# A change to a kernel

A Trainium2 kernel in Tile. Each change is traced through the code before it is run; then its result is given, and at the end why.

## The inputs

From the reference program:

~~~python
D_MODEL = 1024
BATCH = 1
SEQ = 256
DEPTH = 2
HEAD_DIM = 64
ROPE_THETA = 10000.0
SWA_HEADS = 16
SWA_KV_HEADS = 4
SWA_WINDOW = 128
SWA_BLOCK = 128
SWA_Q = SWA_HEADS * HEAD_DIM
SWA_KV = SWA_KV_HEADS * HEAD_DIM
SWA_IN = SWA_Q + 2 * SWA_KV
NSA_HEADS = 16
NSA_KV_HEADS = 4
CMP_LEN = 32
CMP_STRIDE = 16
CMP_HIDDEN = 256
SEL_BLOCK = 64
SEL_TOPN = 16
NSA_WINDOW = 512
NSA_QCHUNK = 32
SEL_FORCE = 1e4
NSA_Q = NSA_HEADS * HEAD_DIM
NSA_KV = NSA_KV_HEADS * HEAD_DIM
NSA_IN = NSA_Q + 6 * NSA_KV + 3 * NSA_HEADS
D_FF = 3584
N_EXPERTS = 8
TOP_K = 2
DN_ALPHA = (2 * DEPTH) ** 0.25
DN_BETA = (8 * DEPTH) ** -0.25
LN_EPS = 1e-5
NEG_INF = -1e30
N_EVEN = (DEPTH + 1) // 2
N_ODD = DEPTH // 2
kernel_name = 'hybrid_swa_sink_nsa_moe_deepnorm'
~~~

The reference program's inputs, by name, type and shape:

~~~text
x: float32 [1, 256, 1024]
a_w_in: float32 [1, 1024, 1536]
a_w_out: float32 [1, 1024, 1024]
a_sinks: float32 [1, 16]
b_w_in: float32 [1, 1024, 2608]
b_w_out: float32 [1, 1024, 1024]
b_cmp_pos_k: float32 [1, 32, 64]
b_cmp_pos_v: float32 [1, 32, 64]
b_cmp_k_w1: float32 [1, 2048, 256]
b_cmp_k_w2: float32 [1, 256, 64]
b_cmp_v_w1: float32 [1, 2048, 256]
b_cmp_v_w2: float32 [1, 256, 64]
ffn_w_gate: float32 [1, 1024, 3584]
ffn_w_up: float32 [1, 1024, 3584]
ffn_w_down: float32 [1, 3584, 1024]
moe_router: float32 [1, 1024, 8]
moe_w_gate: float32 [1, 8, 1024, 3584]
moe_w_up: float32 [1, 8, 1024, 3584]
moe_w_down: float32 [1, 8, 3584, 1024]
ln_gain: float32 [2, 2, 1024]
ln_bias: float32 [2, 2, 1024]
~~~

## The kernel

This version passes the check below. Parts that the changes do not touch are left out, as marked.

~~~python
from contextlib import ExitStack
import numpy as np
import concourse.bass as bass
import concourse.tile as tile
from concourse import mybir
from concourse._compat import with_exitstack
F32 = mybir.dt.float32
F32R = mybir.dt.float32r
BF16 = mybir.dt.bfloat16
I32 = mybir.dt.int32
AF = mybir.ActivationFunctionType
OP = mybir.AluOpType
AX = mybir.AxisListType
P = 128
S = 256
NT = S // P
D = 1024
KT = D // P
HD = 64
NH = 16
NKV = 4
G = NH // NKV
# ... lines 23 to 25 left out
NE = 8
CMP_LEN = 32
CMP_STRIDE = 16
NCMP = (S - CMP_LEN) // CMP_STRIDE + 1
CP = 16
CMP_HID = 256
SWA_IN = 1536
NSA_IN = 2608
SCALE = HD ** -0.5
ALPHA = 4 ** 0.25
EPS = 1e-5
# ... lines 37 to 43 stand in the diff
    inv = f32(1.0) / (f32(10000.0) ** (np.arange(0, HD, 2, dtype=f32) / f32(HD)))
# ... lines 45 to 57 stand in the diff
    c = np.arange(CP)[None, :]
    seen = ((CMP_STRIDE * c + CMP_LEN - 1 <= np.arange(S)[:, None]) & (c < NCMP)) * 1.0
    cmp_mask = np.stack([np.where(seen > 0, 0.0, NEG), seen], 1)
    fl = np.concatenate([eye, np.broadcast_to(j, (P, P)), np.broadcast_to(np.arange(NE)[None, :], (P, NE)),
                         np.full((P, 1), -0.5), (i // CP == np.arange(8)[None, :]) * 1.0], 1)
    return {"rope": rope.astype(f32), "cbf": bf.astype(bf16), "cf": fl.astype(f32),
            "cmask": cmp_mask.astype(f32)}
@with_exitstack
def trunk(ctx: ExitStack, tc: tile.TileContext, a, out, dbg=None):
    nc = tc.nc
    dbg = dbg or {}
    PE, ACT, DVE, POOL, SP = nc.tensor, nc.scalar, nc.vector, nc.gpsimd, nc.sync
    const = ctx.enter_context(tc.tile_pool(name="const", bufs=1))
    act = ctx.enter_context(tc.tile_pool(name="act", bufs=1))
    wts = ctx.enter_context(tc.tile_pool(name="wts", bufs=1))
# ... lines 73 to 123 stand in the diff
        return parts
    def mm3(ps, lhs, w, first, last):
        (xh, xl), (wh, wl) = lhs, w
        PE.matmul(ps, xh, wh, start=first, stop=False)
        PE.matmul(ps, xh, wl, start=False, stop=False)
        PE.matmul(ps, xl, wh, start=False, stop=last)
    def gemm(ps, T, part, k0, kt, cols=slice(None)):
        wh, wl = part
        for k in range(wh.shape[1]):
            mm3(ps, (T[0][:, k0 + k, :], T[1][:, k0 + k, :]), (wh[:, k, cols], wl[:, k, cols]),
                k0 + k == 0, k0 + k == kt - 1)
    def new_T():
        return tuple(act.tile([P, KT, P], F32R, name=n, tag=n, bufs=2) for n in ("Th", "Tl"))
    def transposed(src):
        T = new_T()
        for h in range(2):
            ps = bank().rearrange("p (k t) -> p k t", k=4)
            for k in range(4):
                PE.transpose(ps[:, k, :], src[:, (4 * h + k) * P:(4 * h + k + 1) * P], ident)
            split(T[0][:, 4 * h:4 * h + 4, :], T[1][:, 4 * h:4 * h + 4, :], ps)
        return T
    class Lazy(dict):
        def __init__(self, make):
            super().__init__()
            self.make = make
# ... lines 149 to 174 stand in the diff
            gens = [g for g in gens if next(g, gens) is not gens]
    def together_gen(*gens):
        gens = list(gens)
        while gens:
            gens = [g for g in gens if next(g, gens) is not gens]
            yield
    def run(*gens):
        for g in gens:
            yield from g
    class Norm:
        def __init__(self, xs, i, j):
            self.xs = xs
            self.at = i, j
            self.pre = [act.tile([P, D], F32, name="x", tag="x", bufs=4) for _ in range(NT)]
            self.st = [act.tile([P, 2, 6], F32, name="st", bufs=2) for _ in range(NT)]
        def load(self, gain, bias):
            i, j = self.at
            self.gain, self.bias = gain, bias
# ... lines 193 to 199 stand in the diff
            s = slice(h * 512, (h + 1) * 512)
            DVE.scalar_tensor_tensor(self.pre[t][:, s], self.xs[t][:, s], ALPHA, ps, op0=OP.mult, op1=OP.add)
            self.stats(t, h)
        def stats(self, t, h):
            DVE.bn_stats(self.st[t][:, h, :], self.pre[t][:, h * 512:(h + 1) * 512])
        def apply(self, t):
            mv = act.tile([P, 4], F32, name="mv", bufs=2)
            DVE.bn_aggr(mv[:, 0:2], self.st[t])
            DVE.tensor_scalar_add(mv[:, 2:3], mv[:, 1:2], EPS)
            POOL.tensor_tensor(mv[:, 3:4], mv[:, 2:3], mhalf, op=OP.pow)
            for h in range(2):
                s = slice(h * 512, (h + 1) * 512)
# ... lines 212 to 234 stand in the diff
        DVE.tensor_tensor(A, A, B, op=OP.add)
        return A
    def four_T(src):
        pb = bank().rearrange("p (k t) -> p k t", k=4)
# ... lines 239 to 251 stand in the diff
        k = rotate(pool, ps, t, NKV)
        kd = pool.tile([P, 2, NKV, 2, HD], F32R, name="kd", tag="p", bufs=PB)
# ... lines 254 to 273 stand in the diff
        def add(j):
# ... lines 275 to 281 stand in the diff
                    j == 0, j == KT - 1)
# ... lines 283 to 297 stand in the diff
    def plan_swiglu(w):
        back = None
        for wg, wu, wd in w:
            for c in range(NFC):
                f = slice(c * FC, (c + 1) * FC)
                plan(wg[:, f])
                plan(wu[:, f])
                if back is not None:
                    plan(back)
                back = wd[f, :]
# ... lines 308 to 316 left out
    plan(w1s[1], False)
    plan(wb[:, KW + 280:KW + 560])
    plan(w1s[2], False)
    plan(w1s[3], False)
    for c in (0, 512):
        plan(wb[:, c:c + 512])
    for h in range(2):
        plan(wo[:, h * 512:(h + 1) * 512])
# ... lines 325 to 330 stand in the diff
    SP.dma_start(nsink[:, 0, :], a["a_sinks"].to_broadcast([P, NH]))
    DVE.tensor_scalar_mul(nsink[:, 1, :], nsink[:, 0, :], -1.0)
    with tc.tile_pool(name="swa", bufs=1) as pool:
        PT, PB = 6, 6
        kT = pool.tile([P, 2, NKV, S], F32R, name="kT")
        v = pool.tile([P, NT, NKV, HD], F32, name="v")
        qT = [pool.tile([P, NH, P], F32R, name=f"qT{t}") for t in range(NT)]
        def keys_values(ps, t):
            ps = ps.rearrange("p (h d) -> p h d", d=HD)
            ts = slice(t * P, (t + 1) * P)
            ACT.activation(v[:, t], ps[:, NKV:, :], AF.Copy)
            yield from keys(pool, kT[:, 0, :, ts], kT[:, 1, :, ts], ps[:, :NKV, :], t)
# ... lines 343 to 350 stand in the diff
                      skip_group_check=True)
            for i in range(2):
# ... lines 353 to 366 stand in the diff
                DVE.tensor_scalar(p[:, i, :], p[:, i, :], mx[:, 5, i:i + 1], None, op0=OP.mult)
            yield
            pb = bank()[:, :2 * nk]
            for k in range(t + 1):
                for i in range(2):
# ... lines 372 to 378 stand in the diff
                for i in range(2):
                    n = 2 * k + i
                    PE.matmul(po[i * HD:(i + 1) * HD, :P], v[:, k, g, :], pt[:, n * P:(n + 1) * P],
# ... lines 382 to 396 stand in the diff
            if whole:
                parts = take(2)
                for t in range(n):
                    for i, part in enumerate(parts):
                        gemm(ps[t], Ts[t], part, i * KT // 2, KT)
            else:
                for i in range(2):
                    part, = take()
                    for t in range(n):
                        gemm(ps[t], Ts[t], part, i * KT // 2, KT)
        def down(c, hTs, ys, last, between=None):
            def add(t, i, part):
                for k in range(2):
                    for o in range(2):
                        mm3(ys[t][o], (hTs[t][0][:, 2 * i + k, :], hTs[t][1][:, 2 * i + k, :]),
                            (part[0][:, k, o * 512:(o + 1) * 512], part[1][:, k, o * 512:(o + 1) * 512]),
                            c == 0 and i + k == 0, c == NFC - 1 and i + k == 2)
            if last is None:
                for i in range(2):
                    part, = take()
                    for t in range(n):
                        add(t, i, part)
                    if i == 0 and between:
                        between()
            else:
                if between:
                    between()
                parts = take(2)
# ... lines 425 to 432 stand in the diff
            for c in range(NFC):
                gs = [bank() for _ in range(n)]
                gate_up(gs, Ts, c == 0)
                hs = []
                for t in range(n):
# ... lines 438 to 457 left out
                if ys is None:
                    ys = [[bank() for _ in range(2)] for _ in range(n)]
                follow(c)
                back = (lambda between=None, c=c, hTs=hTs, ys=ys, last=last:
                        down(c, hTs, ys, last if c == NFC - 1 else None, between))
# ... lines 463 to 481 stand in the diff
            ACT.dma_start(posn[:, k, :], a[pos][0].rearrange("(k s) d -> k (s d)", s=2))
        wk2 = pool.tile([P, 2, 2, HD], F32, name="wk2")
        wv2 = pool.tile([P, 2, HD], F32, name="wv2")
        for e in range(2):
            ACT.dma_start(wk2[:, :, e, :], a["b_cmp_k_w2"][0].rearrange("(k p) d -> p k d", p=P))
        ACT.dma_start(wv2, a["b_cmp_v_w2"][0].rearrange("(k p) d -> p k d", p=P))
        gate = pool.tile([P, NT, NH, 3], F32, name="gate")
        kT = pool.tile([P, 2, NKV, 2, S], F32R, name="kT")
        v = pool.tile([P, NT, 2, NKV, HD], F32, name="v")
        qT = [pool.tile([P, NH, P], F32R, name=f"qT{t}") for t in range(NT)]
        kcc = pool.tile([P, NKV, 2, CP], F32R, name="kcc")
        vcc = pool.tile([P, 2, 4, 2, HD], F32, name="vcc")
        cT = [pool.tile([P, NKV, S], F32, name="cT", tag="p", bufs=PB) for _ in range(2)]
        def blocks_in(ps, t):
            ps = ps.rearrange("p (h d) -> p h d", d=HD)
            ds = []
            for k in range(2):
                src = rotate(pool, ps[:, :NKV, :], t, NKV) if k == 0 else ps[:, NKV:, :]
                d = pool.tile([P, NKV, 2, HD], F32, name="d", tag="pt", bufs=PT)
                ACT.activation(d, twice(src), AF.Copy)
                ds.append(d)
            yield
            for k in range(2):
                (ACT.copy if k else DVE.tensor_copy)(cT[k][:, :, t * P:(t + 1) * P], four_T(ds[k]))
        def compress():
# ... lines 507 to 514 left out
                X = pool.tile([P, CMP_LEN // 2, NKV, CP], F32, name="X", tag="p", bufs=PB)
# ... lines 516 to 559 left out
            pb = bank().rearrange("p (u d) -> p u d", d=HD)
# ... lines 561 to 568 left out
        def selected(ps, t):
            ps = ps.rearrange("p (h d) -> p h d", d=HD)
            ts = slice(t * P, (t + 1) * P)
            ACT.activation(v[:, t, 0], ps[:, NKV:, :], AF.Copy)
            yield from keys(pool, kT[:, 0, :, 0, ts], kT[:, 1, :, 0, ts], ps[:, :NKV, :], t)
        def window(ps, t):
            ts = slice(t * P, (t + 1) * P)
            ACT.activation(v[:, t, 1].rearrange("p g d -> p (g d)")[:, :24], ps[:, 256:], AF.Copy)
            yield from keys(pool, kT[:, 0, :, 1, ts], kT[:, 1, :, 1, ts],
                            ps[:, :256].rearrange("p (h d) -> p h d", d=HD), t)
        def window_gates(ps, t):
            ACT.activation(v[:, t, 1].rearrange("p g d -> p (g d)")[:, 24:], ps[:, :232], AF.Copy)
            gt = gate[:, t].rearrange("p h b -> p (h b)")
            DVE.tensor_scalar_max(gt, ps[:, 232:], -80.0)
            ACT.activation(gt, gt, AF.Exp, scale=-1.0)
# ... lines 584 to 693 stand in the diff
    rt = moe.tile([P, KT, NE], F32, name="rt")
    rt2 = moe.tile([P, KT, 2, NE], F32R, name="rt2")
    ACT.dma_start(rt, a["moe_router"][0].rearrange("(k p) e -> p k e", p=P))
# ... lines 697 to 707 stand in the diff
        DVE.tensor_tensor(lg[:, t, :], ps[:, :NE], low, op=OP.add)
    def b8(x):
        return x.unsqueeze(2).to_broadcast([P, NT, NE])
    io = iota8.unsqueeze(1).to_broadcast([P, NT, NE])
    top = moe.tile([P, 2, NT], F32, name="top")
    hot = moe.tile([P, 2, NT, NE], F32, name="hot")
    tmp = moe.tile([P, NT, NE], F32, name="tmp")
# ... lines 715 to 718 left out
        DVE.scalar_tensor_tensor(tmp, tmp, 100.0, io, op0=OP.mult, op1=OP.add)
        DVE.tensor_reduce(idx, tmp, axis=AX.X, op=OP.min)
# ... lines 721 to 730 left out
    ps = bank()
    slot = moe.tile([P, NT, NE], F32, name="slot")
# ... lines 733 to 738 left out
    ps = bank()
# ... lines 740 to 742 left out
    count = moe.tile([P, 1], I32, name="count")
# ... lines 744 to 754 left out
    DVE.tensor_tensor(gates, gates, tmp, op=OP.add)
    norm = Norm(xs, 1, 1)
    acc = norm.pre
    for t in range(NT):
        ACT.activation(acc[t], xs[t], AF.Copy, scale=ALPHA)
    norm.load(*(act.tile([P, D], F32, name="x", tag="x", bufs=4) for _ in range(2)))
    class Expert:
        def __init__(self, slot_e, gate_e):
            self.slot, self.gate = slot_e, gate_e
        def gather(self):
# ... lines 765 to 776 left out
            ps = bank()
            for t in range(NT):
                PE.transpose(ps[:, t * P:(t + 1) * P], pick[:, t, :].bitcast(F32), ident)
            self.back = moe.tile([P, NT, P], F32R, name="back", bufs=2)
            ACT.activation(self.back, ps[:, :NT * P].rearrange("p (t q) -> p t q", t=NT), AF.Copy)
            ps = bank()
            for t in range(NT):
# ... lines 784 to 799 stand in the diff
    def job(e):
        def follow(c):
            if c == NFC - 2 and e + 1 < len(experts):
                experts[e + 1].gather()
        return Lazy(lambda t: experts[e].T), follow, experts[e].combine
    swiglu(moe, [job(e) for e in range(len(experts))], 1, 2)
    if dbg.get("over", True):
        over = nc.values_load(count[0:1, :], min_val=0, max_val=S)
        with tc.If(over > CAP):
            DVE.tensor_scalar_add(slot, slot, -float(CAP))
            with tc.For_i(0, NE, 1) as e:
                own_e = moe.tile([P, 2, NT, 1], F32, name="own_e")
                DVE.tensor_copy(own_e[:, 0], slot[:, :, bass.ds(e, 1)])
# ... lines 813 to 820 stand in the diff
    for t in range(NT):
        for h in range(2):
            norm.stats(t, h)
        norm.apply(t)
        SP.dma_start(out[0, t * P:(t + 1) * P, :], acc[t])
# ... lines 826 to 843 left out
~~~

## The check

Each version is built for the chip and then run in the instruction-level simulator with its race detector on. The run must end, and the outputs must be finite and agree with the reference within bounds. A version can fail by a data race, a semaphore race, a deadlock, NaN or inf, wrong values, a read of memory that it has not written, or a refusal by the build. The simulator fills memory that was never written with NaN and refuses most reads of bytes that still belong to an earlier tile. Tile gives a tile its slot at its first write; tiles of one tag take their slots in the order in which the code first writes them, while other ready work may be reordered; a deadlock over slots is found when the kernel is built. The race detector takes semaphore waits and drains, with what follows from them, as order. Queue order serves between TensorE's matmuls and transposes, except in the row-tile case below; on another engine it does not order a compute instruction's write after an earlier compute instruction's read, whatever the distance. It also counts as data races, when nothing orders them, two engines on one PSUM bank and 32-partition quadrant, reads included; two matmuls from different row tiles of one tiling mode into one bank and quadrant; and two Pool instructions in which different Q7 cores both read or both write the same 16 partitions, the cores being counted from each operand's start partition. A wait on an engine's compute instruction covers its earlier compute instructions. Most reads of SBUF or PSUM bytes last written under another tensor's name are refused, padding included.

## Change 1, to the kernel above

~~~diff
--- before.py
+++ after.py
@@ -37,7 +37,9 @@
 NEG = -1e30
 CAP = 128
 RAW = 5
+LIVE = 3
 MORE = 4
+LAG = 3
 def constants():
     import ml_dtypes
     f32, bf16 = np.float32, ml_dtypes.bfloat16
@@ -45,13 +47,12 @@
     ang = np.arange(S, dtype=f32)[:, None] * inv[None, :].astype(f32)
     cos, sin = np.cos(ang).astype(f32), np.sin(ang).astype(f32)
     rope = np.stack([np.concatenate([cos, cos], 1), np.concatenate([-sin, sin], 1)], 1)
+    rope = np.concatenate([rope, rope * f32(SCALE)], 1)
     i, j = np.arange(P)[:, None], np.arange(P)[None, :]
     tri = np.where(j <= i, 0.0, NEG)
     upper = np.where(j > i, 0.0, NEG)
-    full = np.zeros((P, P))
     masks = np.stack([np.concatenate([tri] * 4, 1),
-                      np.concatenate([upper, tri] * 2, 1),
-                      np.concatenate([full, tri] * 2, 1)], 1)
+                      np.concatenate([upper, tri] * 2, 1)], 1)
     eye = np.eye(P)
     before = (i < j) * 1.0
     bf = np.concatenate([eye, before, np.ones((P, P)), masks.reshape(P, -1)], 1)
@@ -73,51 +74,58 @@
     psum = ctx.enter_context(tc.tile_pool(name="psum", bufs=8, space=bass.MemoryType.PSUM))
     def bank(dtype=F32):
         return psum.tile([P, 512], dtype, name="ps", tag="ps")
-    cbf = const.tile([P, 3 * P + 3 * 512], BF16, name="cbf")
+    cbf = const.tile([P, 3 * P + 2 * 512], BF16, name="cbf")
     cf = const.tile([P, 2 * P + NE + 9], F32, name="cf")
-    rope = const.tile([P, NT, 2, HD], F32, name="rope")
+    rope = const.tile([P, NT, 4, HD], F32, name="rope")
     cmask = const.tile([P, NT, 2, CP], F32, name="cmask")
     xs = [act.tile([P, D], F32, name="x", tag="x", bufs=4) for _ in range(NT)]
-    SP.dma_start(cf, a["cf"])
-    for t in range(NT):
-        SP.dma_start(xs[t], a["x"][0, t * P:(t + 1) * P, :])
+    SP.dma_start(cf[:, :P], a["cf"][:, :P])
+    SP.dma_start(xs[0], a["x"][0, :P, :])
     ident, iota, iota8, mhalf, own = (
         cf[:, :P], cf[:, P:2 * P], cf[:, 2 * P:2 * P + NE], cf[:, 2 * P + NE:2 * P + NE + 1], cf[:, 2 * P + NE + 1:])
     identb, before, ones = cbf[:, :P], cbf[:, P:2 * P], cbf[:, 2 * P:3 * P]
-    mask_tri, mask_band, mask_full = (cbf[:, 3 * P + 512 * k:3 * P + 512 * (k + 1)] for k in range(3))
+    mask_tri, mask_band = (cbf[:, 3 * P + 512 * k:3 * P + 512 * (k + 1)] for k in range(2))
     def split(hi, lo, src):
         ACT.activation(hi, src, AF.Copy)
         DVE.tensor_tensor(lo, src, hi.bitcast(F32), op=OP.subtract)
     PART = 2048
-    order, ready = [], []
-    state = {"fed": 0, "used": 0, "last": 0, "raws": 0, "more": None}
-    LIVE = 3
+    order, raws, ready = [], [], []
+    state = {"loaded": 0, "ahead": RAW, "more": None, "there": 0}
     def new_raw():
-        state["raws"] += 1
         pool, n = state["more"] or (None, 0)
-        if state["raws"] % (RAW + n) < n:
-            return pool.tile([P, PART], F32, name="more", tag="more", bufs=n)
-        return wts.tile([P, PART], F32, name="raw", tag="raw", bufs=RAW)
-    def plan(src, exact=True):
+        if state["there"] < n:
+            state["there"] += 1
+            return pool.tile([P, PART], F32, name="more", tag="more", bufs=n), 1
+        return wts.tile([P, PART], F32, name="raw", tag="raw", bufs=RAW), 0
+    def plan(src, exact=True, part=PART):
         kt, cols = src.shape[0] // P, src.shape[1]
-        n = max(i for i in range(1, PART // cols + 1) if kt % i == 0)
+        n = max(i for i in range(1, part // cols + 1) if kt % i == 0)
         for k0 in range(0, kt, n):
             order.append((src[k0 * P:(k0 + n) * P, :], n, cols, exact))
+    def load():
+        while state["loaded"] < len(order) and len(raws) < state["ahead"]:
+            src, n, cols, exact = order[state["loaded"]]
+            state["loaded"] += 1
+            raw, there = new_raw()
+            raw = raw[:, :n * cols].rearrange("p (k f) -> p k f", k=n)
+            SP.dma_start(raw, src.rearrange("(k p) f -> p k f", p=P))
+            raws.append((raw, exact, there))
     def feed():
-        src, n, cols, exact = order[state["fed"]]
-        state["fed"] += 1
-        raw = new_raw()[:, :n * cols]
-        SP.dma_start(raw.rearrange("p (k f) -> p k f", k=n), src.rearrange("(k p) f -> p k f", p=P))
-        if not exact:
-            ready.append((raw.rearrange("p (k f) -> p k f", k=n),))
-            return
-        hi, lo = (wts.tile([P, PART], F32R, name=x, tag=x, bufs=LIVE)[:, :n * cols] for x in ("hi", "lo"))
-        split(hi, lo, raw)
-        ready.append(tuple(v.rearrange("p (k f) -> p k f", k=n) for v in (hi, lo)))
-    def take(count=1):
-        state["used"] += state["last"]
-        state["last"] = count
-        while state["fed"] < min(len(order), max(state["used"] + LIVE, state["used"] + count)):
+        load()
+        raw, exact, there = raws.pop(0)
+        state["there"] -= there
+        if exact:
+            n, cols = raw.shape[1:]
+            hi, lo = (wts.tile([P, PART], F32R, name=x, tag=x, bufs=LIVE)[:, :n * cols]
+                      .rearrange("p (k f) -> p k f", k=n) for x in ("hi", "lo"))
+            split(hi, lo, raw)
+            ready.append((hi, lo))
+        else:
+            ready.append((raw,))
+        load()
+    def take(count=1, spare=None):
+        spare = max(0, LIVE - count) if spare is None else spare
+        while (raws or state["loaded"] < len(order)) and len(ready) < count + spare:
             feed()
         parts = ready[:count]
         del ready[:count]
@@ -149,26 +157,34 @@
         def __missing__(self, t):
             self[t] = self.make(t)
             return self[t]
-    def project(Ts, width, outs, whole=False):
+    def project(Ts, width, outs, whole=0):
         outs.update({t: bank()[:, :width] for t in range(NT)})
+        k0 = 0
         if whole:
-            parts = take(2)
+            Ts[0]
+            parts = take(whole)
             for t in range(NT):
                 for i, part in enumerate(parts):
-                    gemm(outs[t], Ts[t], part, i * KT // 2, KT)
+                    gemm(outs[t], Ts[t], part, i * KT // whole, KT)
                     yield
-        else:
-            for i in range(2):
-                part, = take()
-                for t in range(NT):
-                    gemm(outs[t], Ts[t], part, i * KT // 2, KT)
-                    yield
+        while not whole and k0 < KT:
+            part, = take()
+            for t in range(NT):
+                gemm(outs[t], Ts[t], part, k0, KT)
+                yield
+            k0 += part[0].shape[1]
+    def one(g):
+        next(g, None)
+        yield
+    def after(n, g):
+        for _ in range(n):
+            yield
+        yield from g
     def weave(main, *side):
-        side = list(side)
         for _ in main:
             for g in side:
                 next(g, None)
-        together(*side)
+        return side
     def together(*gens):
         gens = list(gens)
         while gens:
@@ -193,7 +209,7 @@
             for dst, src in ((gain, a["ln_gain"]), (bias, a["ln_bias"])):
                 ACT.dma_start(dst, src[i, j:j + 1, :].to_broadcast([P, D]))
         def load_raw(self):
-            gb = new_raw()
+            gb = wts.tile([P, PART], F32, name="raw", tag="raw", bufs=RAW)
             self.load(gb[:, :D], gb[:, D:])
             return self
         def add(self, t, h, ps):
@@ -212,23 +228,27 @@
                 v = self.pre[t][:, s]
                 DVE.scalar_tensor_tensor(v, v, mv[:, 0:1], self.gain[:, s], op0=OP.subtract, op1=OP.mult)
                 DVE.scalar_tensor_tensor(v, v, mv[:, 3:4], self.bias[:, s], op0=OP.mult, op1=OP.add)
-    def out_half(oTs, norm):
+        def close(self, t, Ts):
+            if t == 1:
+                Ts[0]
+            self.apply(t)
+    def out_half(oTs, norm, Ts):
         ps = [bank() for _ in range(NT)]
-        parts = take(2)
+        parts = take(2, 1)
         for t in range(NT):
             for i, part in enumerate(parts):
                 gemm(ps[t], oTs[t], part, i * KT // 2, KT)
             norm.add(t, 1, ps[t])
-            norm.apply(t)
+            norm.close(t, Ts)
     def keep(name, xs):
         if name in dbg:
             for t in range(NT):
                 SP.dma_start(dbg[name][t * P:(t + 1) * P, :], xs[t])
-    def rotate(pool, ps, t, n):
+    def rotate(pool, ps, t, n, scaled=0):
         A, B = (pool.tile([P, 8, HD], F32, name="rot", tag="pt", bufs=PT)[:, :n, :] for _ in range(2))
         H = HD // 2
         def tab(k, lo, hi):
-            return rope[:, t, k, lo:hi].unsqueeze(1).to_broadcast([P, n, hi - lo])
+            return rope[:, t, 2 * scaled + k, lo:hi].unsqueeze(1).to_broadcast([P, n, hi - lo])
         DVE.tensor_tensor(A, ps, tab(0, 0, HD), op=OP.mult)
         DVE.tensor_tensor(B[:, :, :H], ps[:, :, H:], tab(1, 0, H), op=OP.mult)
         DVE.tensor_tensor(B[:, :, H:], ps[:, :, :H], tab(1, H, HD), op=OP.mult)
@@ -239,13 +259,14 @@
         for g in range(4):
             PE.transpose(pb[:, g, :], src[:, g].rearrange("p a d -> p (a d)"), ident)
         return pb
-    def queries(pool, dst, ps, t):
-        q = rotate(pool, ps.rearrange("p (h d) -> p h d", d=HD), t, 8)
+    def queries(pool, dst, ps, t, gap=1):
+        q = rotate(pool, ps.rearrange("p (h d) -> p h d", d=HD), t, 8, 1)
         qs = pool.tile([P, 8, 2, HD], F32R, name="qs", tag="p", bufs=PB)
         split(qs[:, :, 0, :], qs[:, :, 1, :], q)
-        yield
-        ACT.activation(dst[:, 0:4, :], four_T(qs[:, 0:4].bitcast(F32)), AF.Copy)
-        DVE.tensor_copy(dst[:, 4:8, :], four_T(qs[:, 4:8].bitcast(F32)))
+        for _ in range(gap):
+            yield
+        for h in (0, 4):
+            ACT.activation(dst[:, h:h + 4, :], four_T(qs[:, h:h + 4].bitcast(F32)), AF.Copy)
     def twice(k):
         return k.unsqueeze(2).to_broadcast([P, NKV, 2, HD])
     def keys(pool, hi, lo, ps, t):
@@ -254,20 +275,16 @@
         split(kd[:, 0], kd[:, 1], twice(k))
         yield
         ACT.activation(hi, four_T(kd[:, 0].bitcast(F32)), AF.Copy)
-        DVE.tensor_copy(lo, four_T(kd[:, 1].bitcast(F32)))
+        ACT.activation(lo, four_T(kd[:, 1].bitcast(F32)), AF.Copy)
     def attention(units, done):
         units = list(units)
         n = len(units)
-        for i in range(n + 2):
-            if i < n:
-                next(units[i])
-            if 0 <= i - 1 < n:
-                next(units[i - 1])
-            if 0 <= i - 2 < n:
-                next(units[i - 2], None)
-                done(i - 2)
-            if i < n:
-                next(units[i])
+        for i in range(n + LAG + 1):
+            for back in (1, LAG, 0, LAG + 1):
+                if 0 <= i - back < n:
+                    next(units[i - back], None)
+                    if back == LAG + 1:
+                        done(i - back)
             yield
     def out_first(oTs, norm):
         ps, cur = [], []
@@ -275,7 +292,7 @@
             if j == 0:
                 ps.extend(bank() for _ in range(NT))
             if j % 4 == 0:
-                cur[:] = take()
+                cur[:] = take(1, 1 + j // 4)
             wh, wl = cur[0]
             for t in range(NT):
                 mm3(ps[t], (oTs[t][0][:, j, :], oTs[t][1][:, j, :]), (wh[:, j % 4, :], wl[:, j % 4, :]),
@@ -283,15 +300,20 @@
                 if j == KT - 1:
                     norm.add(t, 0, ps[t])
         return add
-    def pairs(unit, oTs, norm):
+    def pairs(units, oTs, norm):
         add = out_first(oTs, norm)
+        every, ends = [], {}
+        for j in range(KT):
+            every += units(j)
+            ends[len(every) - 1] = j
         def done(i):
-            if i % NT == 0 and i >= NT:
-                add(i // NT - 1)
-        yield from attention((unit(t, j) for j in range(KT) for t in range(NT)), done)
+            if ends.get(i, 0) > 0:
+                add(ends[i] - 1)
+        yield from attention(every, done)
         add(KT - 1)
     wa, wo = a["a_w_in"][0], a["a_w_out"][0]
-    for c in (1024, 0, 512):
+    plan(wa[:, 1024:1536], part=PART // 2)
+    for c in (0, 512):
         plan(wa[:, c:c + 512])
     for h in range(2):
         plan(wo[:, h * 512:(h + 1) * 512])
@@ -325,6 +347,12 @@
     plan_swiglu([(a["moe_w_gate"][0, e], a["moe_w_up"][0, e], a["moe_w_down"][0, e])
                  for e in range(dbg.get("experts", NE))])
     Ts = Lazy(lambda t: transposed(xs[t]))
+    state["ahead"] = 2
+    load()
+    SP.dma_start(xs[1], a["x"][0, P:, :])
+    state["ahead"] = RAW
+    load()
+    SP.dma_start(cf[:, P:], a["cf"][:, P:])
     SP.dma_start(cbf, a["cbf"])
     SP.dma_start(rope, a["rope"].rearrange("(t p) k d -> p t k d", p=P))
     nsink = const.tile([P, 2, NH], F32, name="nsink")
@@ -343,8 +371,8 @@
         def unit(t, j):
             g, nk = j // 2, (t + 1) * P
             hs = slice(2 * j, 2 * j + 2)
-            mx = pool.tile([P, 6, 2], F32, name="mx", bufs=4)
-            p = pool.tile([P, 2, S], F32, name="p", tag="p2", bufs=4)[:, :, :nk]
+            mx = pool.tile([P, 6, 2], F32, name="mx", bufs=6)
+            p = pool.tile([P, 2, S], F32, name="p", tag="p2", bufs=5)[:, :, :nk]
             ps = bank()[:, :2 * nk]
             s = ps.rearrange("p (h k) -> p h k", h=2)
             PE.matmul(ps, identb, (mask_band if t else mask_tri)[:, :2 * nk], start=True, stop=False,
@@ -353,14 +381,13 @@
                 for part in range(2):
                     PE.matmul(s[:, i, :], qT[t][:, 2 * j + i, :], kT[:, part, g, :nk], start=False,
                               stop=i == 1 and part == 1, skip_group_check=True)
-            DVE.tensor_reduce(mx[:, 0, :], s, axis=AX.X, op=OP.max)
-            DVE.scalar_tensor_tensor(mx[:, 1, :], mx[:, 0, :], -SCALE, nsink[:, 1, hs], op0=OP.mult, op1=OP.min)
+            DVE.tensor_reduce(mx[:, 0, :], s, axis=AX.X, op=OP.max, negate=True)
+            DVE.tensor_tensor(mx[:, 1, :], mx[:, 0, :], nsink[:, 1, hs], op=OP.min)
+            for i in range(2):
+                ACT.activation(p[:, i, :], s[:, i, :], AF.Exp, bias=mx[:, 1, i:i + 1], accum_out=mx[:, 4, i:i + 1])
+            yield
             DVE.tensor_tensor(mx[:, 2, :], mx[:, 1, :], nsink[:, 0, hs], op=OP.add)
-            for i in range(2):
-                ACT.activation(p[:, i, :], s[:, i, :], AF.Exp, bias=mx[:, 1, i:i + 1], scale=SCALE,
-                               accum_out=mx[:, 4, i:i + 1])
             ACT.activation(mx[:, 3, :], mx[:, 2, :], AF.Exp)
-            yield
             DVE.tensor_tensor(mx[:, 5, :], mx[:, 3, :], mx[:, 4, :], op=OP.add)
             DVE.reciprocal(mx[:, 5, :], mx[:, 5, :])
             for i in range(2):
@@ -372,7 +399,7 @@
                     n = 2 * k + i
                     PE.transpose(pb[:, n * P:(n + 1) * P], p[:, i, k * P:(k + 1) * P], ident)
             pt = pool.tile([P, 2 * S], F32, name="pt", tag="pt", bufs=PT)[:, :2 * nk]
-            (ACT.copy if j % 2 else DVE.tensor_copy)(pt, pb)
+            ACT.activation(pt, pb, AF.Copy)
             yield
             po = bank()
             for k in range(t + 1):
@@ -382,15 +409,19 @@
                               start=k == 0, stop=k == t, skip_group_check=True)
             split(oTs[t][0][:, j, :], oTs[t][1][:, j, :], po[:, :P])
         ps_kv, ps_q = {}, [{}, {}]
-        for _ in project(Ts, 512, ps_kv, True):
+        for _ in project(Ts, 512, ps_kv, 4):
             pass
-        weave(project(Ts, 512, ps_q[0]), run(*(keys_values(ps_kv[t], t) for t in range(NT))))
-        weave(project(Ts, 512, ps_q[1]), run(*(queries(pool, qT[t][:, 0:8, :], ps_q[0][t], t) for t in range(NT))))
-        oTs = [new_T() for t in range(NT)]
+        together(*weave(project(Ts, 512, ps_q[0]), run(*(keys_values(ps_kv[t], t) for t in range(NT)))))
+        oTs = Lazy(lambda t: new_T())
         norm = Norm(xs, 0, 0).load_raw()
-        together(run(*(queries(pool, qT[t][:, 8:16, :], ps_q[1][t], t) for t in range(NT))), pairs(unit, oTs, norm))
-    out_half(oTs, norm)
-    xs = norm.pre
+        att = pairs(lambda j: [unit(0, j), unit(1, j)], oTs, norm)
+        rest = weave(project(Ts, 512, ps_q[1]),
+                     run(*(queries(pool, qT[t][:, 0:8, :], ps_q[0][t], t) for t in range(NT))), after(2, att))
+        together(*rest, *(after(t, queries(pool, qT[t][:, 8:16, :], ps_q[1][t], t, 3)) for t in range(NT)))
+    x1 = norm.pre
+    Ts = Lazy(lambda t: transposed(x1[t]))
+    out_half(oTs, norm, Ts)
+    xs = x1
     keep("x1", xs)
     def swiglu(pool, jobs, n, hbufs):
         def gate_up(ps, Ts, whole):
@@ -425,8 +456,7 @@
                 for t in range(n):
                     for i, part in enumerate(parts):
                         add(t, i, part)
-                    for o in range(2):
-                        last(t, o, ys[t][o])
+                    last(t, ys[t])
         back = None
         for job, (Ts, follow, last) in enumerate(jobs):
             ys = None
@@ -463,19 +493,18 @@
         back()
     with tc.tile_pool(name="ffn", bufs=1) as pool:
         norm = Norm(xs, 0, 1).load_raw()
-        def add_ffn(t, o, ps):
-            norm.add(t, o, ps)
-            if o == 1:
-                norm.apply(t)
-        x1 = xs
-        swiglu(pool, [(Lazy(lambda t: transposed(x1[t])), lambda c: None, add_ffn)], NT, 2 * NT)
-    xs = norm.pre
+        x2 = norm.pre
+        Tb = Lazy(lambda t: transposed(x2[t]))
+        def add_ffn(t, ys):
+            for o in range(2):
+                norm.add(t, o, ys[o])
+            norm.close(t, Tb)
+        swiglu(pool, [(Ts, lambda c: None, add_ffn)], NT, 2 * NT)
+    xs, Ts = norm.pre, Tb
     keep("x2", xs)
     SP.dma_start(cmask, a["cmask"].rearrange("(t p) k c -> p t k c", p=P))
-    x2 = xs
-    Ts = Lazy(lambda t: transposed(x2[t]))
     with tc.tile_pool(name="nsa", bufs=1) as pool:
-        PT, PB = 6, 4
+        PT, PB = 8, 4
         posT = pool.tile([P, 2, CMP_LEN // 2], F32, name="posT")
         posn = pool.tile([CMP_LEN // 2, 2, P], F32, name="posn")
         for k, pos in enumerate(("b_cmp_pos_k", "b_cmp_pos_v")):
@@ -584,110 +613,110 @@
             DVE.tensor_scalar_add(gt, gt, 1.0)
             DVE.reciprocal(gt, gt)
             yield
-        pcTs = Lazy(lambda t: pool.tile([P, 2, P], F32, name=f"pcT{t}"))
-        def compressed(t, u):
+        pcT = pool.tile([P, NT, 2, P], F32, name="pcT")
+        def compressed(u):
             hs = slice(8 * u, 8 * u + 8)
-            ps = bank()[:, :256].rearrange("p (h a c) -> p h a c", h=8, c=CP)
-            for i in range(8):
-                PE.matmul(ps[:, i].rearrange("p a c -> p (a c)"), qT[t][:, 8 * u + i, :],
-                          kcc[:, 2 * u + i // G].rearrange("p a c -> p (a c)"), start=True, stop=True)
-            pc = pool.tile([P, 8, CP], F32, name="pc", bufs=2)
-            sm = pool.tile([P, 3, 8], F32, name="sm", bufs=2)
+            ps = bank().rearrange("p (t h a c) -> p t h a c", t=NT, h=8, c=CP)
+            for t in range(NT):
+                for i in range(8):
+                    PE.matmul(ps[:, t, i].rearrange("p a c -> p (a c)"), qT[t][:, 8 * u + i, :],
+                              kcc[:, 2 * u + i // G].rearrange("p a c -> p (a c)"), start=True, stop=True)
+            pc = pool.tile([P, NT, 8, CP], F32, name="pc", bufs=1)
+            sm = pool.tile([P, 3, NT, 8], F32, name="sm", bufs=1)
             def over(k):
-                return cmask[:, t, k, :].unsqueeze(1).to_broadcast([P, 8, CP])
+                return cmask[:, :, k, :].unsqueeze(2).to_broadcast([P, NT, 8, CP])
             def per_head(x):
-                return x.unsqueeze(2).to_broadcast([P, 8, CP])
-            DVE.tensor_tensor(pc, ps[:, :, 0, :], over(0), op=OP.add)
-            DVE.tensor_tensor(pc, pc, ps[:, :, 1, :], op=OP.add)
-            DVE.tensor_reduce(sm[:, 0, :], pc, axis=AX.X, op=OP.max)
-            DVE.tensor_tensor(pc, pc, per_head(sm[:, 0, :]), op=OP.subtract)
-            ACT.activation(pc, pc, AF.Exp, scale=SCALE)
+                return x.unsqueeze(3).to_broadcast([P, NT, 8, CP])
+            DVE.tensor_tensor(pc, ps[:, :, :, 0, :], over(0), op=OP.add)
+            DVE.tensor_tensor(pc, pc, ps[:, :, :, 1, :], op=OP.add)
+            DVE.tensor_reduce(sm[:, 0], pc, axis=AX.X, op=OP.max)
+            DVE.tensor_tensor(pc, pc, per_head(sm[:, 0]), op=OP.subtract)
+            ACT.activation(pc, pc, AF.Exp)
             yield
             DVE.tensor_tensor(pc, pc, over(1), op=OP.mult)
-            DVE.tensor_reduce(sm[:, 1, :], pc, axis=AX.X, op=OP.add)
-            DVE.tensor_scalar_max(sm[:, 1, :], sm[:, 1, :], 1e-30)
-            DVE.reciprocal(sm[:, 1, :], sm[:, 1, :])
-            DVE.tensor_tensor(sm[:, 2, :], sm[:, 1, :], gate[:, t, hs, 0], op=OP.mult)
-            DVE.tensor_tensor(pc, pc, per_head(sm[:, 2, :]), op=OP.mult)
-            yield
-            pb = bank()[:, :P]
-            PE.transpose(pb, pc.rearrange("p h c -> p (h c)"), ident)
-            DVE.tensor_copy(pcTs[t][:, u, :], pb)
-        def unit(t, j):
-            g, nk = j // 2, (t + 1) * P
-            per = 2 if t == 0 else 1
-            mx = pool.tile([P, 4, 2, 2], F32, name="mx", bufs=4)
-            p = pool.tile([P, 2, 2, S], F32, name="p", tag="p", bufs=PB)[:, :, :, :nk]
-            views = []
-            for b in range(2 // per):
-                ps = bank()
-                s = ps.rearrange("p (h b k) -> p h b k", h=per, b=2)
-                diagonal = ps.rearrange("p (n k) -> p n k", k=nk)[:, :, t * P:]
-                mask = [diagonal, identb, mask_tri[:, :2 * per * P].rearrange("p (n k) -> p n k", k=P)]
-                if t == 0:
-                    PE.matmul(*mask, start=True, stop=False, skip_group_check=True)
-                for i in range(per):
-                    for part in range(2):
-                        PE.matmul(s[:, i], qT[t][:, 2 * j + per * b + i, :], kT[:, part, g, :, :nk],
-                                  start=t > 0 and part == 0, stop=t == 0 and i + part == per, skip_group_check=True)
-                if t > 0:
-                    PE.matmul(*mask, start=False, stop=True, skip_group_check=True)
-                hs = slice(per * b, per * (b + 1))
-                DVE.tensor_reduce(mx[:, 0, hs, :], s, axis=AX.X, op=OP.max)
-                DVE.tensor_scalar_mul(mx[:, 1, hs, :], mx[:, 0, hs, :], -SCALE)
-                for i in range(per):
-                    k = per * b + i
-                    for br in range(2):
-                        ACT.activation(p[:, k, br, :], s[:, i, br, :], AF.Exp, bias=mx[:, 1, k, br:br + 1],
-                                       scale=SCALE, accum_out=mx[:, 2, k, br:br + 1])
-            yield
-            DVE.reciprocal(mx[:, 3], mx[:, 2])
-            DVE.tensor_tensor(mx[:, 3], mx[:, 3], gate[:, t, 2 * j:2 * j + 2, 1:3], op=OP.mult)
-            for i in range(2):
+            DVE.tensor_reduce(sm[:, 1], pc, axis=AX.X, op=OP.add)
+            DVE.tensor_scalar_max(sm[:, 1], sm[:, 1], 1e-30)
+            DVE.reciprocal(sm[:, 1], sm[:, 1])
+            DVE.tensor_tensor(sm[:, 2], sm[:, 1], gate[:, :, hs, 0], op=OP.mult)
+            DVE.tensor_tensor(pc, pc, per_head(sm[:, 2]), op=OP.mult)
+            yield
+            yield
+            pb = bank()[:, :NT * P].rearrange("p (t q) -> p t q", t=NT)
+            for t in range(NT):
+                PE.transpose(pb[:, t, :], pc[:, t].rearrange("p h c -> p (h c)"), ident)
+            ACT.activation(pcT[:, :, u, :], pb, AF.Copy)
+        sums = {}
+        def unit(t, j, heads):
+            g, nk, n = j // 2, (t + 1) * P, len(heads)
+            hs = slice(2 * j + heads[0], 2 * j + heads[0] + n)
+            mx = pool.tile([P, 3, 2, 2], F32, name="mx", bufs=6)[:, :, :n, :]
+            p = pool.tile([P, 512], F32, name="p", tag="pt", bufs=PT).rearrange("p (h b k) -> p h b k", h=n, b=2)
+            ps = bank()
+            s = ps.rearrange("p (h b k) -> p h b k", h=n, b=2)
+            diagonal = ps.rearrange("p (n k) -> p n k", k=nk)[:, :, t * P:]
+            mask = [diagonal, identb, mask_tri[:, :2 * n * P].rearrange("p (n k) -> p n k", k=P)]
+            if t == 0:
+                PE.matmul(*mask, start=True, stop=False, skip_group_check=True)
+            for i, h in enumerate(heads):
+                for part in range(2):
+                    PE.matmul(s[:, i], qT[t][:, 2 * j + h, :], kT[:, part, g, :, :nk],
+                              start=t > 0 and part == 0, stop=t == 0 and i + part == n, skip_group_check=True)
+            if t > 0:
+                PE.matmul(*mask, start=False, stop=True, skip_group_check=True)
+            DVE.tensor_reduce(mx[:, 0], s, axis=AX.X, op=OP.max, negate=True)
+            for i in range(n):
                 for br in range(2):
-                    DVE.tensor_scalar(p[:, i, br, :], p[:, i, br, :], mx[:, 3, i, br:br + 1], None, op0=OP.mult)
-            yield
-            pts = []
-            for k in range(t + 1):
-                pb = bank().rearrange("p (b i q) -> p b i q", b=2, i=2)
+                    ACT.activation(p[:, i, br, :], s[:, i, br, :], AF.Exp, bias=mx[:, 0, i, br:br + 1],
+                                   accum_out=mx[:, 1, i, br:br + 1])
+            yield
+            DVE.reciprocal(mx[:, 2], mx[:, 1])
+            DVE.tensor_tensor(mx[:, 2], mx[:, 2], gate[:, t, hs, 1:3], op=OP.mult)
+            for i in range(n):
                 for br in range(2):
-                    for i in range(2):
-                        PE.transpose(pb[:, br, i, :], p[:, i, br, k * P:(k + 1) * P], ident)
-                pt = pool.tile([P, 2, 2, P], F32, name="pt", tag="pt", bufs=PT)
-                (ACT.copy if k else DVE.tensor_copy)(pt, pb)
-                pts.append(pt)
-            yield
-            po = bank()[:, :P]
-            PE.matmul(po, vcc[:, j // 4, j % 4].rearrange("p e d -> p (e d)"), pcTs[t][:, j // 4, :], start=True,
-                      stop=False, skip_group_check=True)
-            for k in range(t + 1):
-                for br in range(2):
-                    for i in range(2):
-                        PE.matmul(po[i * HD:(i + 1) * HD, :], v[:, k, br, g, :], pts[k][:, br, i, :], start=False,
-                                  stop=k == t and br == 1, skip_group_check=True)
-            split(oTs[t][0][:, j, :], oTs[t][1][:, j, :], po)
+                    DVE.tensor_scalar(p[:, i, br, :], p[:, i, br, :], mx[:, 2, i, br:br + 1], None, op0=OP.mult)
+            yield
+            steps = [(i, br, k) for k in range(t + 1) for br in range(2) for i in range(n)]
+            pb = bank()
+            for m, (i, br, k) in enumerate(steps):
+                PE.transpose(pb[:, m * P:(m + 1) * P], p[:, i, br, k * P:(k + 1) * P], ident)
+            pt = pool.tile([P, 512], F32, name="pt", tag="pt", bufs=PT)
+            ACT.activation(pt, pb, AF.Copy)
+            yield
+            if heads[0] == 0:
+                sums[t, j] = bank()[:, :P]
+            po = sums[t, j]
+            for m, (i, br, k) in enumerate(steps):
+                h = heads[i]
+                PE.matmul(po[h * HD:(h + 1) * HD, :], v[:, k, br, g, :], pt[:, m * P:(m + 1) * P],
+                          start=k + br == 0, stop=False, skip_group_check=True)
+            if heads[-1] == 1:
+                PE.matmul(po, vcc[:, j // 4, j % 4].rearrange("p e d -> p (e d)"), pcT[:, t, j // 4, :], start=False,
+                          stop=True, skip_group_check=True)
+                split(oTs[t][0][:, j, :], oTs[t][1][:, j, :], po)
         ps = [{} for _ in range(6)]
-        for _ in project(Ts, 512, ps[0], True):
+        for _ in project(Ts, 512, ps[0], 2):
             pass
-        weave(project(Ts, 512, ps[1]), run(*(blocks_in(ps[0][t], t) for t in range(NT))))
         comp = compress()
-        weave(project(Ts, 280, ps[2]), run(*(selected(ps[1][t], t) for t in range(NT))))
+        together(*weave(project(Ts, 512, ps[1]), run(*(blocks_in(ps[0][t], t) for t in range(NT)), one(comp))))
+        together(*weave(project(Ts, 280, ps[2]), run(one(comp), *(selected(ps[1][t], t) for t in range(NT)))))
         next(comp)
+        together(*weave(project(Ts, 280, ps[3]), run(*(window(ps[2][t], t) for t in range(NT)))))
         next(comp)
-        next(comp)
-        weave(project(Ts, 280, ps[3]), run(*(window(ps[2][t], t) for t in range(NT))))
-        next(comp)
-        weave(project(Ts, 512, ps[4]), comp, run(*(window_gates(ps[3][t], t) for t in range(NT))))
-        weave(project(Ts, 512, ps[5]), run(*(queries(pool, qT[t][:, 0:8, :], ps[4][t], t) for t in range(NT)),
-                                           together_gen(*(compressed(t, 0) for t in range(NT)))))
-        oTs = [new_T() for t in range(NT)]
+        together(*weave(project(Ts, 512, ps[4]), run(one(comp), *(window_gates(ps[3][t], t) for t in range(NT)), one(comp))))
+        oTs = Lazy(lambda t: new_T())
         norm = Norm(xs, 1, 0).load_raw()
-        together(run(*(queries(pool, qT[t][:, 8:16, :], ps[5][t], t) for t in range(NT)),
-                     together_gen(*(compressed(t, 1) for t in range(NT)))), pairs(unit, oTs, norm))
+        att = pairs(lambda j: [unit(1, j, (0,)), unit(1, j, (1,)), unit(0, j, (0, 1))], oTs, norm)
+        rest = weave(project(Ts, 512, ps[5]),
+                     run(one(comp), *(queries(pool, qT[t][:, 0:8, :], ps[4][t], t) for t in range(NT))), after(3, att))
+        together(compressed(0), *rest,
+                 *(after(t, queries(pool, qT[t][:, 8:16, :], ps[5][t], t, 3)) for t in range(NT)),
+                 after(7, compressed(1)))
     moe = ctx.enter_context(tc.tile_pool(name="moe", bufs=1))
-    state["more"] = (moe, MORE)
-    out_half(oTs, norm)
-    xs = norm.pre
+    state.update(more=(moe, MORE), ahead=RAW + MORE)
+    x3 = norm.pre
+    Ts = Lazy(lambda t: transposed(x3[t]))
+    out_half(oTs, norm, Ts)
+    xs = x3
     keep("x3", xs)
     if dbg.get("stop") == "x3":
         return
@@ -697,11 +726,10 @@
     split(rt2[:, :, 0, :], rt2[:, :, 1, :], rt)
     lg = moe.tile([P, NT, NE], F32, name="lg")
     for t in range(NT):
-        T = transposed(xs[t])
         ps = bank()
         for k in range(KT):
             for part in range(2):
-                PE.matmul(ps[:, :2 * NE], T[part][:, k, :], rt2[:, k].rearrange("p a e -> p (a e)"),
+                PE.matmul(ps[:, :2 * NE], Ts[t][part][:, k, :], rt2[:, k].rearrange("p a e -> p (a e)"),
                           start=k + part == 0, stop=k + part == KT)
         low = moe.tile([P, NE], F32, name="low", bufs=2)
         DVE.tensor_copy(low, ps[:, NE:2 * NE])
@@ -784,16 +812,20 @@
                 PE.matmul(ps[:, :1], pick[:, t, :].bitcast(F32), self.gate(t), start=t == 0, stop=t == NT - 1)
             self.share = moe.tile([P, 1], F32, name="share", bufs=2)
             DVE.tensor_copy(self.share, ps[:, :1])
-        def combine(self, _, o, y):
-            s = slice(o * 512, (o + 1) * 512)
-            yh, yl = (moe.tile([P, 512], F32R, name=x, tag=x, bufs=2) for x in ("yh", "yl"))
-            ACT.activation(yh, y, AF.Identity, scale=self.share)
-            DVE.scalar_tensor_tensor(yl, y, self.share, yh.bitcast(F32), op0=OP.mult, op1=OP.subtract)
-            for t in range(NT):
-                ps = bank()
-                PE.matmul(ps, self.back[:, t, :], yh, start=True, stop=False)
-                PE.matmul(ps, self.back[:, t, :], yl, start=False, stop=True)
-                DVE.tensor_tensor(acc[t][:, s], acc[t][:, s], ps, op=OP.add)
+        def combine(self, _, ys):
+            parts = []
+            for y in ys:
+                yh, yl = (moe.tile([P, 512], F32R, name=x, tag=x, bufs=2) for x in ("yh", "yl"))
+                ACT.activation(yh, y, AF.Identity, scale=self.share)
+                DVE.scalar_tensor_tensor(yl, y, self.share, yh.bitcast(F32), op0=OP.mult, op1=OP.subtract)
+                parts.append((yh, yl))
+            for o, (yh, yl) in enumerate(parts):
+                s = slice(o * 512, (o + 1) * 512)
+                for t in range(NT):
+                    ps = bank()
+                    PE.matmul(ps, self.back[:, t, :], yh, start=True, stop=False)
+                    PE.matmul(ps, self.back[:, t, :], yl, start=False, stop=True)
+                    DVE.tensor_tensor(acc[t][:, s], acc[t][:, s], ps, op=OP.add)
     experts = [Expert(lambda t, e=e: slot[:, t, e:e + 1], lambda t, e=e: gates[:, t, e:e + 1])
                for e in range(dbg.get("experts", NE))]
     experts[0].gather()
@@ -813,8 +845,8 @@
                 DVE.tensor_copy(own_e[:, 1], gates[:, :, bass.ds(e, 1)])
                 x = Expert(lambda t: own_e[:, 0, t, :], lambda t: own_e[:, 1, t, :])
                 x.gather()
-                del order[:], ready[:]
-                state.update(fed=0, used=0, last=0)
+                del order[:], raws[:], ready[:]
+                state.update(loaded=0, there=0)
                 plan_swiglu([tuple(a[w][0, bass.ds(e, 1)].rearrange("a r c -> (a r) c")
                                    for w in ("moe_w_gate", "moe_w_up", "moe_w_down"))])
                 swiglu(moe, [(Lazy(lambda t: x.T), lambda c: None, x.combine)], 1, 2)
~~~

### Trace

1. Inventory, in diff order.
- `LIVE` and `LAG` constants. Host tables: `rope` becomes [256,4,64], `masks` two blocks.
- `cbf` 1408 columns, `cf` loaded in two pieces, `rope` tile [P,2,4,64].
- Weight feed: lists `raws`, `ready`, `load`, `take(count, spare)`; tags raw (5), more (4), hi/lo (3).
- `project(whole=n)`, `one`, `after`, `weave` returning its side generators.
- `load_raw` takes a raw slot directly. `close` adds `Ts[0]`, so Th/Tl and banks.
- `queries` scaled with a gap; copies move to ACT.
- `attention` gets LAG 3; `out_first` and `pairs` regroup.
- SWA `unit`: negated max, mx 6, p2 5.
- `swiglu` `last(t, ys[t])`; NSA PT=8; `compressed(u)` over both t; `unit(t, j, heads)` with `sums`; comp reordered.
- `ahead=RAW+MORE`; router uses `Ts[t]`; `combine` handles both halves; loop reset.

2. Tables. Stack gives [256,2,64]; concatenation on axis 1 gives [256,4,64]. `tab` reads `2 * scaled + k`: rows 2,3 carry SCALE = 1/8, a power of two. Queries pass 1, keys pass 0, so scores arrive scaled, and every Exp drops `scale=SCALE`. The bias also loses SCALE. `cbf` is 384+1024 columns on both sides. `ident` needs only `cf[:, :P]`; `iota` and `mhalf` are read in code after the second DMA.

3. Does `take(4)` deadlock with three hi/lo slots? The first plan uses part 1024: 1024//512 = 2 k-tiles, four parts. hi0..hi2 fill the slots, and hi3 needs hi0 released. hi0's last readers are the gemms for t=0 and t=1. The t=1 gemm is later in code than the t=0 gemm on hi3, so strict order would lock. It needs only hi0, lo0, `Ts[1]` and its own bank, however. `Ts[1]` needs xs[1], the second Th/Tl slot and banks first written in the order T0, T0, outs0, T1, T1, outs1: six at most. None needs hi3, and ready work may pass a blocked write. hi3 then gets its slot and t=0 finishes.

4. Other feeds. `take()` has spare 2: one used plus two ready. After ps_q[1], two wo parts are ready. `take(1, 1)` at j=0 feeds none; `take(1, 2)` at j=4 feeds two: cur plus two is three. `take(2, 1)` in `out_half` comes after `add(KT - 1)` and holds three.

5. Raw tag. At `load_raw` five unprocessed raws hold the slots; gb waits for r1's split, r6 for r2's, r7 for r3's. Each later raw needs a split earlier in use than itself, while gb keeps one slot until `apply(1)`. No cycle. In MoE, `there` counts only more tiles still in `raws`; at most four more and five raw. In the overflow loop the order is exhausted, and lists and counters are cleared together.

6. Attention timing. `for back in (1, LAG, 0, LAG + 1)`: B(i-1), C(i-3), A(i), D(i-4). The four segments match three yields. SWA p2: after C(i-3), p of i-2, i-1, i: three of five. `ends` for SWA is {1:0, 3:1, ...}; add(0) at j=1's end, add(6) at j=7's, then add(7).

7. SWA starts. ps_q[1] yields four times. Step 1: q0; step 2: q0 copied, q1 begins; step 3: q1 copied, then att i=0, so qT[:, 0:8] is written. Heads 8-15 finish at together steps 4 and 5; unit 8 starts at step 7. oTs is first written at i=4, after the last project gemm in code.

8. NSA starts. Weave steps: comp; q0; q0/q1; q1 done, then att i=0. `compressed(0)` writes pcT at together step 4, ahead of att i=4 in that round. Heads 8-15 land at steps 4, 5; `compressed(1)` runs steps 8 to 11. Unit 12 starts at step 12; unit 13's D reads pcT u=1 at i=17. Good.

9. NSA `unit`. n=1: p is [1,2,256]; n=2: [2,2,128]. `steps` has four entries either way, filling 512 columns. For t=0 stop falls at i+part=2; for t=1 the mask closes. Head 0 starts on partitions 0-63, head 1 on 64-127. The Trainium skill's PSUM page has `first_mm` clear only written quadrants, so head 1's start leaves head 0's sum. The vcc matmul accumulates on all four quadrants, already set. k+br==0 occurs once per head.

10. Slots. Tag pt at C(i-3): three p, pt(i-4) and the new one: five; rotate adds two: within eight. Tag p loses the unit's tile; the two late qs fit four. PSUM: out_first two, `sums` one, ps[5] two early, plus transient ones: under eight in code order.

11. `compressed`: ps [2,8,2,16] is 512 fp32, one bank; patterns have at most three free dims. A fully masked row gives exp(0)=1 times seen 0. `sm` and `pc` with one buffer: u=1 starts after u=0's last read in code.

12. comp and take order. Old nexts 1-3 came after ps2, next 4 between ps3 and ps4. Now segment 3 is after ps2 and 4 after ps3, so w1s[2], w1s[3] keep their place. Segments 1, 2 moved into the ps1 and ps2 weaves; if segment 2 takes a weight it would steal ps2's second part. Lines 507-568 are left out, as is the number of segments (seven nexts are given). Undecided.

13. Space in NSA: wts 90112; act about 32960; const 6368; nsa printed tiles: 3072 small, kT 16384, v 4096, qT 16384, kcc 512, vcc 4096, p 16384, pt 16384, pcT 2048, pc 1024, sm 192, mx 384 = 80960. Sum 210400 against about 212,800: about 2,400 bytes remain for compress's unseen tiles. No total can be formed.

14. `combine`: two yh and two yl, bufs 2 each. `negate=True` is taken as negating the result; the Trainium skill does not say. x1, x2, x3 are never rebound, so the Lazy transposes read the right tiles. `Ts[0]` in `close` finds Th of oTs[0] free after its gemm.

15. No printed line fails. The riskiest new access is hi3 in `take(4)`, closed by the t=1 gemm on part 0 being independent of it. Remaining risks are the tight NSA space and comp's hidden segments. The forecast is a pass.

Verdict before the run: it passes the check (chance of passing: 70 in 100).

### Result

The version passed the check.

## Why change 1 passed

A near version read memory that it had not written, or went out of bounds:

~~~text
RuntimeError: Attempt to read data for sbuf tensor pcT_2672 (id: 338) accessed memory that's potentially conflicting with
  - kd_276 (line 275, id: 51)
~~~

From that version to this one (the hunks that bear on the fault; 7 others are left out):

~~~diff
--- before.py
+++ after.py
@@ -705,15 +704,14 @@
         next(comp)
         together(*weave(project(Ts, 512, ps[4]), run(one(comp), *(window_gates(ps[3][t], t) for t in range(NT)), one(comp))))
-        state.update(spare=1, ahead=5)
         oTs = Lazy(lambda t: new_T())
         norm = Norm(xs, 1, 0).load_raw()
-        att = pairs(lambda j: [unit(0, j, (0, 1)), unit(1, j, (0,)), unit(1, j, (1,))], oTs, norm)
+        att = pairs(lambda j: [unit(1, j, (0,)), unit(1, j, (1,)), unit(0, j, (0, 1))], oTs, norm)
         rest = weave(project(Ts, 512, ps[5]),
-                     run(one(comp), *(queries(pool, qT[t][:, 0:8, :], ps[4][t], t) for t in range(NT))), after(2, att))
-        together(*rest, compressed(0),
+                     run(one(comp), *(queries(pool, qT[t][:, 0:8, :], ps[4][t], t) for t in range(NT))), after(3, att))
+        together(compressed(0), *rest,
                  *(after(t, queries(pool, qT[t][:, 8:16, :], ps[5][t], t, 3)) for t in range(NT)),
                  after(7, compressed(1)))
     moe = ctx.enter_context(tc.tile_pool(name="moe", bufs=1))
-    state.update(more=(moe, MORE), spare=2, ahead=RING + MORE - 6)
+    state.update(more=(moe, MORE), ahead=RAW + MORE)
     x3 = norm.pre
     Ts = Lazy(lambda t: transposed(x3[t]))
~~~

The riskiest read is `pcT[:, t, j // 4, :]` in the last segment of `unit`. `compressed(0)` has three yields, so it writes `pcT` in its fourth `together` round.

In the passing version `after(3, att)` puts attention trip i=0 in the fourth and last weave round, so trip i runs in together round i. Trip 4 finishes unit 0. That is `unit(1, j, (0,))`, which skips the `heads[-1] == 1` branch. Unit 1 makes the first `pcT` read in round 5, one round after the write. `compressed(0)` also stands ahead of `*rest`, so even within round 4 the write comes first. For u=1, `after(7, compressed(1))` writes in round 11 and unit 13 reads in round 17.

The near version had `after(2, att)`, `*rest` before `compressed(0)`, and `unit(0, j, (0, 1))` first. Trip 4 fell in round 3 and its unit read `pcT` at once, one round before the write. The message names the read of `pcT_2672` over memory of `kd_276`, likely bytes left by an earlier pool's `kd`. The rule is the check's own: most reads of SBUF or PSUM bytes last written under another tensor's name are refused, and this matmul's read of `pcT` is one of them.

Each of the three edits alone was not run.

On a chip. No chip run of this version is shown, and a pass in the simulator leaves that open.

The trace in hindsight. The forecast was right. Step 8 decided it: it places the `pcT` write in together step 4, ahead of attention trip 4, and the u=1 write in step 11 before the read at i=17. Step 15 names `hi3` in `take(4)` as the riskiest access instead, although the near run shows the `pcT` order was the fragile one. The pass settles the doubts left open in steps 12 and 13: the hidden `compress` segments take the right weights, and the pool fits beside the printed 210400 bytes. It also supports step 14's guess on `negate=True`, within the check's bounds. Steps 12 and 13 rested on left-out lines.

To carry over. When generators are interleaved by hand and a tile's writer and reader sit in different ones, count the rounds to the writer's last segment and to the first reader that takes the reading branch. Recount after any change to a delay, the argument order or the unit order.
